# A change to a kernel

A Trainium2 kernel in Tile. Each change is traced through the code before it is run; then its result is given, and at the end why.

## The inputs

From the reference program:

~~~python
D_MODEL = 1024
BATCH = 1
SEQ = 1024
DEPTH = 1
CHUNK = 64
D_MIX = D_MODEL
ATTN_HEADS = 8
ATTN_KV_HEADS = 2
HEAD_DIM = 64
ATTN_GROUP = ATTN_HEADS // ATTN_KV_HEADS
WINDOW = 128
WIN_CHUNKS = WINDOW // CHUNK
BAND = (WIN_CHUNKS + 1) * CHUNK
D_ATTN = ATTN_HEADS * HEAD_DIM
D_KV = ATTN_KV_HEADS * HEAD_DIM
POOL_WINDOWS = (2, 4, 8, 16)
POOL_GROUPS = len(POOL_WINDOWS)
D_POOL = D_MIX - D_ATTN
POOL_GROUP_DIM = D_POOL // POOL_GROUPS
D_IN = D_ATTN + 2 * D_KV + D_POOL
REL_BUCKETS = 32
REL_MAX_DIST = 128
PEER_KEYS = 128
PEER_EXPERTS = PEER_KEYS * PEER_KEYS
PEER_HEADS = 8
PEER_TOPK = 16
PEER_QDIM = 256
PEER_HALF = PEER_QDIM // 2
PEER_TOKEN_BLOCK = 128
EPS = 1e-6
NEG_INF = -1e30
kernel_name = "hybrid_swa_pool_peer_block"
_drawn_inputs = setup_inputs
def setup_inputs(seed: int = 0) -> dict:
    key = jax.random.key(seed)
    ks = jax.random.split(key, 15)
    n = jax.random.normal
    L = DEPTH
    return {
        "x": n(ks[0], (BATCH, SEQ, D_MODEL), jnp.float32),
        "norm1_g": 1.0 + 0.02 * n(ks[1], (L, D_MODEL), jnp.float32),
        "w_in": n(ks[2], (L, D_MODEL, D_IN), jnp.float32) * D_MODEL ** -0.5,
        "q_norm_g": 1.0 + 0.02 * n(ks[3], (L, HEAD_DIM), jnp.float32),
        "k_norm_g": 1.0 + 0.02 * n(ks[4], (L, HEAD_DIM), jnp.float32),
        "attn_sinks": 0.5 * n(ks[5], (L, ATTN_HEADS), jnp.float32),
        "rel_bias": 0.5 * n(ks[6], (REL_BUCKETS, ATTN_HEADS), jnp.float32),
        "pool_w": n(ks[7], (L, POOL_GROUPS, POOL_GROUP_DIM, POOL_GROUP_DIM), jnp.float32) * POOL_GROUP_DIM ** -0.5,
        "pool_scale": 1.0 + 0.02 * n(ks[8], (L, D_POOL), jnp.float32),
        "w_out": n(ks[9], (L, D_MIX, D_MODEL), jnp.float32) * D_MIX ** -0.5,
        "norm2_g": 1.0 + 0.02 * n(ks[10], (L, D_MODEL), jnp.float32),
        "peer_wq": n(ks[11], (L, D_MODEL, PEER_HEADS * PEER_QDIM), jnp.float32) * D_MODEL ** -0.5,
        "peer_subkeys": n(ks[12], (L, PEER_HEADS, 2, PEER_KEYS, PEER_HALF), jnp.float32) * PEER_HALF ** -0.5,
        "peer_u": n(ks[13], (L, PEER_EXPERTS, D_MODEL), jnp.float32) * D_MODEL ** -0.5,
        "peer_v": n(ks[14], (L, PEER_EXPERTS, D_MODEL), jnp.float32) * (PEER_HEADS * PEER_TOPK) ** -0.5,
    }
def setup_inputs(seed=0):
    import zlib
    import numpy as np
    out = dict(_drawn_inputs(seed))
    spreads = {}
    factors = {'norm1_g': 4.596,
     'q_norm_g': 8.0,
     'k_norm_g': 8.0,
     'attn_sinks': 8.0,
     'pool_scale': 15.73,
     'norm2_g': 64.0,
     'rel_bias': 4.738}
    for name, (base, spread) in spreads.items():
        noise = np.random.default_rng([zlib.crc32(name.encode()), seed]).standard_normal(out[name].shape)
        drawn = base * np.exp(spread * noise) if base else spread * noise
        out[name] = __import__('jax').numpy.asarray(drawn.astype(out[name].dtype))
    for name, factor in factors.items():
        out[name] = (out[name] * factor).astype(out[name].dtype)
    return out
~~~

## The kernel

This version passes the check below. Lines that stand in the diff are not repeated here, as marked.

~~~python
from contextlib import ExitStack
import numpy as np
import concourse.bass as bass
# ... lines 4 to 9 stand in the diff
AF = mybir.ActivationFunctionType
OP = mybir.AluOpType
AX = mybir.AxisListType
T, D, P = 1024, 1024, 128
NT = T // P
DC = D // P
HEADS, HD = 8, 64
WINDOWS = (2, 4, 8, 16)
KEYS, PH, TOPK = 128, 8, 16
NEXP = KEYS * KEYS
# ... lines 20 to 29 stand in the diff
    edges = np.array([8, 12, 16, 23, 32, 46, 64, 91])
    large = 7 + (n[:, None] >= edges[None, :]).sum(1)
    bucket = np.where(rel > 0, 16, 0) + np.where(n < 8, n, np.minimum(large, 15))
    hot = (np.arange(32)[:, None] == bucket[None, :]).astype(np.float32)
    t = np.arange(P)
    band = np.zeros((P, 3, 4, P), np.float32)
    for g, w in enumerate(WINDOWS):
        lag = t[None, :] - t[:, None]
        here = (lag >= 0) & (lag < w)
        band[:, 0, g] = here / np.float32(w)
        band[:, 1, g] = ((lag + P) < w) / np.float32(w)
        band[:, 2, g] = here / np.minimum(t + 1, w).astype(np.float32)[None, :]
        for b in (0, 2):
            band[:, b, g] -= np.eye(P, dtype=np.float32)
    iot = np.broadcast_to(np.arange(16, dtype=np.float32)[:, None], (16, 16)).reshape(1, 256)
    return {
        "hot": hot,
# ... lines 47 to 73 stand in the diff
    relb = const("relb", [32, HEADS], a["rel_bias"])
    sinkb = const("sinkb", [P, HEADS], a["sinks"])
    qg = const("qg", [P, HD], a["q_g"])
    kg = const("kg", [P, HD], a["k_g"])
    late = {}
    def late_consts():
        late["band"] = const("band", [P, 3, 4, P], a["band"].rearrange("p (a g t) -> p a g t", a=3, g=4))
        late["poolw"] = const("poolw", [P, 4, P], a["pool_w"].rearrange("g c d -> c g d"))
# ... lines 82 to 98 stand in the diff
        for h in range(HEADS):
            p = ps()
# ... lines 101 to 108 stand in the diff
                                                     ap=[[RW, P], [1, 256]]))
# ... lines 110 to 132 stand in the diff
        V.tensor_tensor(qn.rearrange("p (h d) -> p h d", d=HD), yq.rearrange("p (h d) -> p h d", d=HD),
                        rq[:, 0:8, None].to_broadcast([P, 8, HD]), op=OP.mult)
        kn = W.tile([P, 128], F32, name="kn")
        k3 = kn.rearrange("p (h d) -> p h d", d=HD)
        V.tensor_tensor(k3, ykv[:, :128].rearrange("p (h d) -> p h d", d=HD),
                        rq[:, 8:10, None].to_broadcast([P, 2, HD]), op=OP.mult)
        V.tensor_tensor(k3, k3, gqk[:, None, :].to_broadcast([P, 2, HD]), op=OP.mult)
        yield
        p = ps()
        for g in range(4):
            E.transpose(p[:, g * P:(g + 1) * P], qn[:, g * P:(g + 1) * P], ident)
        qT = W.tile([P, 4, P], F32, name="w2", bufs=6)
        S.activation(qT.rearrange("p g t -> p (g t)"), p, AF.Copy)
        p = ps()
        E.transpose(p[:, :P], kn, ident)
# ... lines 148 to 154 stand in the diff
        kTs = (carry.get("kT"), kT)
        vs = (carry.get("ykv"), ykv)
        for gp in range(2):
            for j in range(2):
                p = ps().rearrange("p (g k) -> p g k", g=2)
                for g in range(2):
                    for b in blks:
                        E.matmul(p[:, g, b * P:(b + 1) * P], qT[j * 64:(j + 1) * 64, 2 * gp + g, :],
                                 kTs[b][j * 64:(j + 1) * 64, :], start=True, stop=True)
                V.scalar_tensor_tensor(prob[:, j, 2 * gp:2 * gp + 2, c0:], p[:, :, c0:], 0.125,
# ... lines 165 to 177 stand in the diff
            S.activation(pr[:, h, :], pr[:, h, :], AF.Exp, bias=neg[:, h:h + 1], accum_out=den[:, h:h + 1])
        yield
        yield
        V.tensor_tensor(den[:, :8], den[:, :8], den[:, 8:16], op=OP.add)
        V.reciprocal(den[:, :8], den[:, :8])
        V.tensor_tensor(pr, pr, den[:, :8, None].to_broadcast([P, 8, 256 - c0]), op=OP.mult)
        yield
        po = ps()
        for j in range(2):
            for b in blks:
                p = ps()
                for g in range(4):
                    E.transpose(p[:, g * P:(g + 1) * P], prob[:, j, g, b * P:(b + 1) * P], ident)
                pT = W.tile([P, 512], F32, name="w2", bufs=6)
                S.activation(pT, p, AF.Copy)
# ... lines 193 to 199 stand in the diff
        ypp = carry.get("yp")
        for g in range(4):
            E.matmul(pd[:, g * P:(g + 1) * P], yp[:, g * P:(g + 1) * P], band[:, 2 if i == 0 else 0, g, :],
                     start=True, stop=(i == 0))
            if i:
                E.matmul(pd[:, g * P:(g + 1) * P], ypp[96:128, g * P:(g + 1) * P], band[96:128, 1, g, :],
                         start=False, stop=True)
        dT = W.tile([P, 512], F32, name="w2", bufs=6)
        S.activation(dT, pd, AF.Copy)
        yield
        pg = ps()
        for g in range(4):
            E.matmul(pg[:, g * P:(g + 1) * P], poolw[:, g, :], dT[:, g * P:(g + 1) * P], start=True, stop=True)
        for g in range(4):
            S.activation(cT[:, 4 + g, :], pg[:, g * P:(g + 1) * P], AF.Copy, scale=pscale[:, g:g + 1])
# ... lines 215 to 220 stand in the diff
        V.tensor_tensor(cand[:, :, :64].rearrange("p h (a b) -> p h a b", a=4),
                        v4[:, :, 0, 0:4, None].to_broadcast([P, PH, 4, 16]),
                        v4[:, :, 1, None, :].to_broadcast([P, PH, 4, 16]), op=OP.add)
        V.tensor_tensor(cand[:, :, 64:].rearrange("p h (a b) -> p h a b", a=12),
                        v4[:, :, 0, 4:, None].to_broadcast([P, PH, 12, 4]),
                        v4[:, :, 1, None, 0:4].to_broadcast([P, PH, 12, 4]), op=OP.add)
        ixf = W.tile([P, PH, 2, 16], F16, name="ixf", bufs=1)
        V.tensor_copy(ixf.rearrange("p h s j -> p (h s j)"), ix.rearrange("p a j -> p (a j)"))
        yield
        best = W.tile([P, PH, 16], F32, name="best", bufs=1)
        pos = W.tile([P, PH, 16], U32, name="pos", bufs=1)
        for h in range(PH):
            top16(cand[:, h, :], best[:, h, :], pos[:, h, :], CW)
            if h % 2:
                yield
        flat = lambda t: t.rearrange("p h r -> p (h r)")
        sh = W.tile([P, 2, 128], U32, name="sh", bufs=1)
        V.tensor_scalar(sh[:, 0, :], flat(pos), 4, None, op0=OP.logical_shift_right)
# ... lines 239 to 256 stand in the diff
                V.tensor_tensor(hit[:, :, :n, :], hit[:, :, :n, :], hit[:, :, n:2 * n, :], op=OP.add)
# ... lines 258 to 431 stand in the diff
    g = {k: np.asarray(v) for k, v in inputs.items()}
    cc = np.ascontiguousarray
    x = g["x"][0]
    order = [h for q in range(4) for h in (q, q + 4)]
    w_in = g["w_in"][0]
    w_q = w_in[:, :512].reshape(D, HEADS, HD)[:, order].reshape(D, 512)
# ... lines 438 to 443 stand in the diff
        "g1": cc(g["norm1_g"][0].reshape(DC, P).T),
        "w_in": cc(np.concatenate([w_q, w_in[:, 512:]], axis=1)),
        "q_g": rep(g["q_norm_g"][0]),
        "k_g": rep(g["k_norm_g"][0]),
        "sinks": rep(g["attn_sinks"][0]),
        "rel_bias": cc(g["rel_bias"]),
        "pool_w": cc(g["pool_w"][0]),
        "pool_scale": cc(g["pool_scale"][0].reshape(4, P).T),
        "w_out": cc(np.concatenate([w_oa, w_out[512:]], axis=0)),
# ... lines 453 to 460 stand in the diff
    a = {k: nc.dram_tensor(k, v.shape, mybir.dt.from_np(v.dtype), kind="ExternalInput").ap()
         for k, v in arrays.items()}
    a["out"] = nc.dram_tensor("out", (T, D), F32, kind="ExternalOutput").ap()
    with tile.TileContext(nc) as tc, ExitStack() as ctx:
        body(tc, ctx, a)
    r = _run(nc, [arrays], core_ids=[0])
    return r.results[0]["out"].reshape(1, T, D)
~~~

## The check

Each version is built for the chip and then run in the instruction-level simulator with its race detector on. The run must end, and the outputs must be finite and agree with the reference within bounds. A version can fail by a data race, a semaphore race, a deadlock, NaN or inf, wrong values, a read of memory that it has not written, or a refusal by the build. The simulator fills memory that was never written with NaN and refuses most reads of bytes that still belong to an earlier tile. Tile gives a tile its slot at its first write; tiles of one tag take their slots in the order in which the code first writes them, while other ready work may be reordered; a deadlock over slots is found when the kernel is built.

## Change 1, to the kernel above

~~~diff
--- before.py
+++ after.py
@@ -4,6 +4,8 @@
 import concourse.tile as tile
 from concourse import mybir
 F32 = mybir.dt.float32
+F32R = mybir.dt.float32r
+BF16 = mybir.dt.bfloat16
 F16 = mybir.dt.float16
 I32 = mybir.dt.int32
 U32 = mybir.dt.uint32
@@ -20,10 +22,20 @@
 EPS = 1e-6
 NEG = -1e30
 LOW = -3.0e38
+COUNTS = (60, 110, 53)
+EARLY = 0.8
 RW = 384
 CW = 112
 GROUP = 2
+GATHERED = (0, 6, 7)
+DENSE = (1, 2, 3, 4, 5)
+ND = len(DENSE)
+DT = ND * P
+NH = DT // 2
 GBUFS = 5
+CHUNK = 4
+TCH = 32
+NTC = DT // TCH
 def shape_consts():
     rel = np.arange(RW) - 255
     n = np.abs(rel)
@@ -47,27 +59,98 @@
         "band": band.reshape(P, 3 * 4 * P),
         "ident": np.eye(P, dtype=np.float32),
         "iot": np.ascontiguousarray(np.broadcast_to(iot, (P, 256))),
+        "iote": np.ascontiguousarray(np.broadcast_to(
+            np.arange(P, dtype=np.float32)[None, :, None], (P, P, 8))).reshape(P, P * 8),
     }
 def body(tc, ctx, a):
     nc = tc.nc
     DR = ctx.enter_context(tc.tile_pool(name="dram", bufs=1, space=bass.MemoryType.DRAM))
     C = ctx.enter_context(tc.tile_pool(name="consts", bufs=1))
     G = ctx.enter_context(tc.tile_pool(name="gather", bufs=GBUFS))
+    PS = ctx.enter_context(tc.tile_pool(name="psum", bufs=1, space=bass.MemoryType.PSUM))
+    V, S, E, Q = nc.vector, nc.scalar, nc.tensor, nc.gpsimd
+    pools = {}
+    def ps():
+        return PS.tile([P, 512], F32, name="ps", bufs=6)
+    x1d = DR.tile([T, D], F32, name="x1d")
+    h2d = DR.tile([T, D], F32, name="h2d")
+    h2Td = DR.tile([ND, P, D], F32, name="h2Td")
+    gd = DR.tile([KEYS // CHUNK, P, NTC, CHUNK, TCH], F32, name="gd")
+    EX = {}
+    out = a["out"]
+    gathers = [(i, s, k) for i in GATHERED for s in range(2) for k in range(128)]
+    tabs = (a["u"], a["v"])
+    st = {"issued": 0, "done": 0, "credit": 0.0}
+    rows = {}
+    def issue(upto):
+        while st["issued"] < min(upto, len(gathers)):
+            i, s, k = gathers[st["issued"]]
+            if i not in EX:
+                return
+            r = G.tile([P, D], F32, name="row")
+            Q.indirect_dma_start(out=r, out_offset=None, in_=tabs[s],
+                                 in_offset=bass.IndirectOffsetOnAxis(ap=EX[i][0][:, k:k + 1], axis=0))
+            rows[st["issued"]] = r
+            st["issued"] += 1
+    def gather_step():
+        n = st["done"]
+        if n >= len(gathers) or gathers[n][0] not in EX:
+            return False
+        i, s, k = gathers[n]
+        if k == 0:
+            tmp = G.tile([P, D], F32, name="row")
+            nc.sync.dma_start(tmp, (x1d if s else h2d)[i * P:(i + 1) * P, :])
+            st["vec"] = PS.tile([P, D], F32, name="vec")
+            S.activation(st["vec"], tmp, AF.Copy)
+            if s == 0:
+                st["act"] = G.tile([P, P], F32, name="act", bufs=2)
+        issue(n + GBUFS - 1)
+        r = rows.pop(n)
+        vec = st["vec"]
+        if s == 0:
+            V.scalar_tensor_tensor(r, r, 1.0, vec, op0=OP.mult, op1=OP.mult, accum_out=st["act"][:, k:k + 1])
+            if k == P - 1:
+                gl = G.tile([P, P], F32, name="act", bufs=2)
+                S.activation(gl, st["act"], AF.Gelu)
+                V.tensor_tensor(gl, gl, EX[i][1], op=OP.mult)
+                st["gl"] = gl
+        else:
+            V.scalar_tensor_tensor(vec, r, st["gl"][:, k:k + 1], vec, op0=OP.mult, op1=OP.add)
+            if k == P - 1:
+                o = G.tile([P, D], F32, name="row")
+                S.activation(o, vec, AF.Copy)
+                nc.sync.dma_start(out[i * P:(i + 1) * P, :], o)
+        st["done"] += 1
+        return True
+    def flow(x):
+        st["credit"] += x
+        while st["credit"] >= 1:
+            st["credit"] -= 1
+            if not gather_step():
+                st["credit"] = 0.0
+    with ExitStack() as c1:
+        front(tc, c1, a, locals())
+    with ExitStack() as c2:
+        back(tc, c2, a, locals())
+    while gather_step():
+        pass
+def front(tc, ctx, a, env):
+    nc = tc.nc
+    C, PS, DR, EX, ps, flow = (env[k] for k in ("C", "PS", "DR", "EX", "ps", "flow"))
+    x1d, h2d, h2Td, gd = (env[k] for k in ("x1d", "h2d", "h2Td", "gd"))
+    V, S, E, Q = nc.vector, nc.scalar, nc.tensor, nc.gpsimd
     W = ctx.enter_context(tc.tile_pool(name="work", bufs=2))
-    PS = ctx.enter_context(tc.tile_pool(name="psum", bufs=8, space=bass.MemoryType.PSUM))
-    ctx.enter_context(tc.manual_schedule())
-    V, S, E, Q = nc.vector, nc.scalar, nc.tensor, nc.gpsimd
-    def ps():
-        return PS.tile([P, 512], F32, name="ps")
-    def const(name, shape, src, dt=F32, eng=None):
-        t = C.tile(shape, dt, name=name)
-        (eng or nc.sync).dma_start(t, src)
+    def const(name, shape, src, dt=F32):
+        t = W.tile(shape, dt, name=name, bufs=1)
+        nc.sync.dma_start(t, src)
         return t
-    def wload(src, name="w"):
-        t = W.tile([P, DC, 512], F32, name="w")
+    def wload(src):
         n = src.shape[1]
+        t = W.tile([P, DC, 256], F32, name="w", bufs=3)
         nc.sync.dma_start(t[:, :, :n], src.rearrange("(c p) n -> p c n", p=P))
         return t
+    def wchunks(src):
+        return [src[:, c:c + 256] for c in range(0, src.shape[1], 256)]
     ident = const("ident", [P, P], a["ident"])
     g1c = const("g1c", [P, DC], a["g1"])
     hot = const("hot", [32, RW], a["hot"])
@@ -82,17 +165,21 @@
         late["pscale"] = const("pscale", [P, 4], a["pool_scale"])
         late["g2b"] = const("g2b", [P, D], a["g2"])
         late["skT"] = const("skT", [P, 2 * PH, KEYS], a["skT"].rearrange("h d n -> d h n"))
-        late["iotf"] = const("iotf", [P, 256], a["iot"])
-        t = C.tile([P, 256], F16, name="iot")
-        V.tensor_copy(t, late["iotf"])
-        late["iot"] = t
-    half = C.tile([P, 16], F32, name="half")
+        f = W.tile([P, D], F32, name="h2", bufs=1)
+        nc.sync.dma_start(f[:, :256], a["iot"])
+        late["iot"] = W.tile([P, 256], F16, name="iot", bufs=1)
+        V.tensor_copy(late["iot"], f[:, :256])
+        f = W.tile([P, D], F32, name="h2", bufs=1)
+        nc.sync.dma_start(f, a["iote"])
+        late["iote"] = W.tile([P, P, 8], BF16, name="iote", bufs=1)
+        V.tensor_copy(late["iote"].rearrange("p e t -> p (e t)"), f)
+    half = W.tile([P, 16], F32, name="half", bufs=1)
     V.memset(half, -0.5)
-    gqk = C.tile([P, HD], F32, name="gqk")
+    gqk = W.tile([P, HD], F32, name="gqk", bufs=1)
     V.tensor_mul(gqk, qg, kg)
-    bias = C.tile([P, HEADS, 256], F32, name="bias")
+    bias = W.tile([P, HEADS, 256], F32, name="bias", bufs=1)
     def make_bias():
-        rep = W.tile([P, D], F32, name="junk", bufs=1)[0:32, :].rearrange("p (h n) -> p h n", h=HEADS)
+        rep = W.tile([P, 2048], F32, name="prob", bufs=1)[0:32, :D].rearrange("p (h n) -> p h n", h=HEADS)
         for h in range(HEADS):
             V.tensor_copy(rep[:, h, :], relb[:, h:h + 1].to_broadcast([32, P]))
         skew = DR.tile([HEADS, P * (RW + 1)], F32, name="skew")
@@ -101,8 +188,7 @@
             E.matmul(p[:, :RW], rep[:, h, :], hot, start=True, stop=True)
             tr = W.tile([P, 512], F32, name="w2", bufs=6)
             S.activation(tr[:, :RW], p[:, :RW], AF.Copy)
-            nc.sync.dma_start(
-                skew[h].rearrange("(p c) -> p c", c=RW + 1)[:, :RW], tr[:, :RW])
+            nc.sync.dma_start(skew[h].rearrange("(p c) -> p c", c=RW + 1)[:, :RW], tr[:, :RW])
         for h in range(HEADS):
             src = skew[h]
             nc.sync.dma_start(bias[:, h, :], bass.AP(tensor=src.tensor, offset=src.offset + 127,
@@ -110,23 +196,19 @@
         V.memset(bias[0:64, :, 192:256], NEG)
         V.memset(bias[64:128, :, 0:64], NEG)
     def rpow(ss, n, scale):
-        r = W.tile([P, 16], F32, name="rs", bufs=8)
+        r = W.tile([P, 16], F32, name="rs", bufs=10)
         V.tensor_scalar(r[:, :n], ss, scale, EPS, op0=OP.mult, op1=OP.add)
-        r2 = W.tile([P, 16], F32, name="rs", bufs=8)
+        r2 = W.tile([P, 16], F32, name="rs", bufs=10)
         Q.tensor_tensor(r2[:, :n], r[:, :n], half[:, :n], op=OP.pow)
         return r2
-    x_nat = a["x"]
-    h2d = DR.tile([T, D], F32, name="h2d")
-    x1d = DR.tile([T, D], F32, name="x1d")
     carry = {}
-    EX = {}
-    def attn(i, rstd, yq, ykv, yp, xt):
-        sq = W.tile([P, D], F32, name="junk", bufs=1)[:, :640]
+    def attn(i, yq, ykv, yp):
+        sq = W.tile([P, 2048], F32, name="prob", bufs=1)
         S.activation(sq[:, :512], yq, AF.Square)
-        S.activation(sq[:, 512:], ykv[:, :128], AF.Square)
-        yield
-        ss = W.tile([P, 16], F32, name="rs", bufs=8)
-        V.tensor_reduce(ss[:, :10], sq.rearrange("p (h d) -> p h d", d=HD), AX.X, OP.add)
+        S.activation(sq[:, 512:640], ykv[:, :128], AF.Square)
+        yield
+        ss = W.tile([P, 16], F32, name="rs", bufs=10)
+        V.tensor_reduce(ss[:, :10], sq[:, :640].rearrange("p (h d) -> p h d", d=HD), AX.X, OP.add)
         rq = rpow(ss[:, :10], 10, 1.0 / HD)
         yield
         qn = W.tile([P, 512], F32, name="w2", bufs=6)
@@ -148,7 +230,7 @@
         kT = W.tile([P, P], F32, name="kT", bufs=3)
         S.activation(kT, p[:, :P], AF.Copy)
         yield
-        prob = W.tile([P, 2, 4, 256], F32, name="prob", bufs=1)
+        prob = W.tile([P, 2048], F32, name="prob", bufs=1).rearrange("p (j g k) -> p j g k", j=2, g=4)
         b4 = bias.rearrange("p (j g) k -> p j g k", j=2)
         c0 = 128 if i == 0 else 0
         blks = (1,) if i == 0 else (0, 1)
@@ -165,13 +247,13 @@
                                        b4[:, j, 2 * gp:2 * gp + 2, c0:], op0=OP.mult, op1=OP.add)
                 yield
         pr = prob.rearrange("p j g k -> p (j g) k")[:, :, c0:]
-        mx = W.tile([P, 16], F32, name="rs", bufs=8)
+        mx = W.tile([P, 16], F32, name="rs", bufs=10)
         V.tensor_reduce(mx[:, :8], pr, AX.X, OP.max)
         V.tensor_tensor(mx[:, :8], mx[:, :8], sinkb, op=OP.max)
-        neg = W.tile([P, 16], F32, name="rs", bufs=8)
+        neg = W.tile([P, 16], F32, name="rs", bufs=10)
         V.tensor_scalar(neg[:, :8], mx[:, :8], -1.0, None, op0=OP.mult)
         V.tensor_tensor(neg[:, 8:16], sinkb, mx[:, :8], op=OP.subtract)
-        den = W.tile([P, 16], F32, name="rs", bufs=8)
+        den = W.tile([P, 16], F32, name="rs", bufs=10)
         yield
         S.activation(den[:, 8:16], neg[:, 8:16], AF.Exp)
         for h in range(8):
@@ -193,7 +275,7 @@
                 E.matmul(po[j * 64:(j + 1) * 64, :], vs[b][:, 128 + j * 64:128 + (j + 1) * 64], pT,
                          start=(b == blks[0]), stop=(b == 1))
                 yield
-        cT = W.tile([P, DC, P], F32, name="cT", bufs=GROUP)
+        cT = W.tile([P, DC, P], F32, name="T8", bufs=6)
         S.activation(cT[:, 0:4, :].rearrange("p g t -> p (g t)"), po, AF.Copy)
         band, poolw, pscale = late["band"], late["poolw"], late["pscale"]
         pd = ps()
@@ -215,6 +297,88 @@
         carry["kT"], carry["ykv"], carry["yp"] = kT, ykv, yp
         carry["cT", i] = cT
         yield
+    def stage1(tiles):
+        xs, xts, rs = {}, {}, {}
+        for i in tiles:
+            xs[i] = W.tile([P, D], F32, name="x", bufs=GROUP + 1)
+            nc.sync.dma_start(xs[i], a["x"][i * P:(i + 1) * P, :])
+            xts[i] = W.tile([P, DC, P], F32, name="T8", bufs=6)
+            nc.sync.dma_start(xts[i], a["xT"].rearrange("(c p) t -> p c t", p=P)[:, :, i * P:(i + 1) * P])
+        wi = wchunks(a["w_in"])
+        wt = [wload(wi[0]), wload(wi[1])]
+        for i in tiles:
+            junk = W.tile([P, 2048], F32, name="prob", bufs=1)[:, :D]
+            ss = W.tile([P, 16], F32, name="rs", bufs=10)
+            S.activation(junk, xs[i], AF.Square, accum_out=ss[:, :1])
+            for d in range(DC):
+                S.activation(xts[i][:, d, :], xts[i][:, d, :], AF.Copy, scale=g1c[:, d:d + 1])
+            r = rpow(ss[:, :1], 1, 1.0 / D)
+            rs[i] = W.tile([P, 1], F32, name="rstd", bufs=2 * GROUP)
+            V.tensor_copy(rs[i], r[:, :1])
+            yield
+        if tiles[0] == 0:
+            make_bias()
+            late_consts()
+        Y = {i: (W.tile([P, 512], F32, name="yq", bufs=GROUP), W.tile([P, 256], F32, name="ykv", bufs=GROUP + 1),
+                 W.tile([P, 512], F32, name="yp", bufs=GROUP + 1)) for i in tiles}
+        where = ((0, 0), (0, 256), (1, 0), (2, 0), (2, 256))
+        for c in range(5):
+            w = wt.pop(0)
+            for i in tiles:
+                p = ps()
+                for d in range(DC):
+                    E.matmul(p[:, :256], xts[i][:, d, :], w[:, d, :], start=(d == 0), stop=(d == DC - 1))
+                b, o = where[c]
+                S.activation(Y[i][b][:, o:o + 256], p[:, :256], AF.Copy, scale=rs[i])
+                yield
+            if c + 2 < 5:
+                wt.append(wload(wi[c + 2]))
+        wo = wchunks(a["w_out"])
+        wt = [wload(wo[0]), wload(wo[1])]
+        for i in tiles:
+            yield from attn(i, *Y[i])
+        cTs = {i: carry.pop(("cT", i)) for i in tiles}
+        for c in range(4):
+            w = wt.pop(0)
+            for i in tiles:
+                p = ps()
+                for k in range(DC):
+                    E.matmul(p[:, :256], cTs[i][:, k, :], w[:, k, :], start=(k == 0), stop=(k == DC - 1))
+                yield
+                V.tensor_tensor(xs[i][:, c * 256:(c + 1) * 256], p[:, :256], xs[i][:, c * 256:(c + 1) * 256],
+                                op=OP.add)
+            if c + 2 < 4:
+                wt.append(wload(wo[c + 2]))
+        for m, i in enumerate(tiles):
+            nc.sync.dma_start(x1d[i * P:(i + 1) * P, :], xs[i])
+            junk = W.tile([P, 2048], F32, name="prob", bufs=1)[:, :D]
+            ss = W.tile([P, 16], F32, name="rs", bufs=10)
+            S.activation(junk, xs[i], AF.Square, accum_out=ss[:, :1])
+            yield
+            r = rpow(ss[:, :1], 1, 1.0 / D)
+            yield
+            h2 = W.tile([P, D], F32, name="h2", bufs=1)
+            V.scalar_tensor_tensor(h2, xs[i], r[:, 0:1], late["g2b"], op0=OP.mult, op1=OP.mult)
+            if i in GATHERED:
+                nc.sync.dma_start(h2d[i * P:(i + 1) * P, :], h2)
+            yield
+            h2T = W.tile([P, DC, P], F32, name="T8", bufs=6)
+            for hf in range(2):
+                p = ps()
+                for d in range(4):
+                    E.transpose(p[:, d * P:(d + 1) * P], h2[:, (hf * 4 + d) * P:(hf * 4 + d + 1) * P], ident)
+                S.activation(h2T[:, hf * 4:hf * 4 + 4, :], p.rearrange("p (d t) -> p d t", d=4), AF.Copy)
+            if i in DENSE:
+                nc.sync.dma_start(h2Td[DENSE.index(i)], h2T.rearrange("p c t -> p (c t)"))
+            carry["h2T", i] = h2T
+            yield
+    def top16(src, val, ind, n):
+        V.max(val[:, 0:8], src)
+        V.max_index(ind[:, 0:8], val[:, 0:8], src)
+        rest = W.tile([P, 128], F32, name="rest", bufs=2)
+        V.match_replace(rest[:, :n], val[:, 0:8], src, LOW)
+        V.max(val[:, 8:16], rest[:, :n])
+        V.max_index(ind[:, 8:16], val[:, 8:16], rest[:, :n])
     def topk(i, vv, ix):
         v4 = vv.rearrange("p (h s) j -> p h s j", s=2)
         cand = W.tile([P, PH, CW], F32, name="cand", bufs=1)
@@ -239,18 +403,17 @@
         V.tensor_scalar(sh[:, 1, :], flat(pos), 2, None, op0=OP.logical_shift_right)
         ij = W.tile([P, 2, 128], F16, name="ij", bufs=1)
         V.scalar_tensor_tensor(ij[:, 0, :], sh[:, 1, :], -12.0, sh[:, 0, :], op0=OP.add, op1=OP.max)
-        st = W.tile([P, 128], F32, name="st", bufs=1)
-        V.tensor_scalar(st, ij[:, 0, :], 4.0, 48.0, op0=OP.mult, op1=OP.add)
-        V.scalar_tensor_tensor(st, ij[:, 0, :], 16.0, st, op0=OP.mult, op1=OP.min)
-        V.tensor_tensor(ij[:, 1, :], flat(pos), st, op=OP.subtract)
-        yield
-        iot = late["iot"]
-        e12 = W.tile([P, 2, 128], F16, name="e12", bufs=1)
+        tm = W.tile([P, 128], F32, name="tm", bufs=1)
+        V.tensor_scalar(tm, ij[:, 0, :], 4.0, 48.0, op0=OP.mult, op1=OP.add)
+        V.scalar_tensor_tensor(tm, ij[:, 0, :], 16.0, tm, op0=OP.mult, op1=OP.min)
+        V.tensor_tensor(ij[:, 1, :], flat(pos), tm, op=OP.subtract)
+        yield
+        e12 = W.tile([P, 2, 128], F32, name="e12", bufs=1)
         for s in range(2):
             hit = W.tile([P, PH, 16, 16], F16, name="hit", bufs=1)
             sel = ij[:, s, :].rearrange("p (h r) -> p h r", h=PH)
             V.tensor_tensor(hit, sel[:, :, None, :].to_broadcast([P, PH, 16, 16]),
-                            iot.rearrange("p (i r) -> p i r", i=16)[:, None, :, :].to_broadcast([P, PH, 16, 16]),
+                            late["iot"].rearrange("p (i r) -> p i r", i=16)[:, None, :, :].to_broadcast([P, PH, 16, 16]),
                             op=OP.is_equal)
             V.tensor_tensor(hit, hit, ixf[:, :, s, :, None].to_broadcast([P, PH, 16, 16]), op=OP.mult)
             for n in (8, 4, 2):
@@ -258,174 +421,226 @@
             V.tensor_tensor(e12[:, s, :].rearrange("p (h r) -> p h r", h=PH), hit[:, :, 0, :], hit[:, :, 1, :],
                             op=OP.add)
             yield
-        idx = W.tile([P, 128], I32, name="idx", bufs=NT)
-        V.scalar_tensor_tensor(idx, e12[:, 0, :], float(KEYS), e12[:, 1, :], op0=OP.mult, op1=OP.add)
-        gate = W.tile([P, PH, 16], F32, name="gate", bufs=NT)
+        keep = i in GATHERED
+        gate = (C if keep else W).tile([P, PH, 16], F32, name=f"gate{i}" if keep else "gate", bufs=1)
         V.tensor_tensor(gate, best, best[:, :, 0:1].to_broadcast([P, PH, 16]), op=OP.subtract)
+        if keep:
+            idx = C.tile([P, 128], I32, name=f"idx{i}", bufs=1)
+            V.scalar_tensor_tensor(idx, e12[:, 1, :], float(KEYS), e12[:, 0, :], op0=OP.mult, op1=OP.add)
         yield
         S.activation(gate, gate, AF.Exp)
         yield
-        sm = W.tile([P, 16], F32, name="rs", bufs=8)
+        sm = W.tile([P, 16], F32, name="rs", bufs=10)
         V.tensor_reduce(sm[:, :8], gate, AX.X, OP.add)
         V.reciprocal(sm[:, :8], sm[:, :8])
         V.tensor_tensor(gate, gate, sm[:, :8, None].to_broadcast([P, PH, 16]), op=OP.mult)
-        EX[i] = (idx, gate.rearrange("p h r -> p (h r)"))
-        yield
-    def top16(src, val, ind, n):
-        V.max(val[:, 0:8], src)
-        V.max_index(ind[:, 0:8], val[:, 0:8], src)
-        rest = W.tile([P, 128], F32, name="rest", bufs=2)
-        V.match_replace(rest[:, :n], val[:, 0:8], src, LOW)
-        V.max(val[:, 8:16], rest[:, :n])
-        V.max_index(ind[:, 8:16], val[:, 8:16], rest[:, :n])
-    def phase_a(tiles):
-        n = len(tiles)
-        xs, xts, rs = {}, {}, {}
-        for i in tiles:
-            xs[i] = W.tile([P, D], F32, name="x", bufs=GROUP)
-            nc.sync.dma_start(xs[i], x_nat[i * P:(i + 1) * P, :])
-            xts[i] = W.tile([P, DC, P], F32, name="xT", bufs=GROUP)
-            nc.sync.dma_start(xts[i], a["xT"].rearrange("(c p) t -> p c t", p=P)[:, :, i * P:(i + 1) * P])
-        wts = {}
-        wts[0] = wload(a["w_in"][:, 0:512])
-        for i in tiles:
-            junk = W.tile([P, D], F32, name="junk", bufs=1)
-            ss = W.tile([P, 16], F32, name="rs", bufs=8)
-            S.activation(junk, xs[i], AF.Square, accum_out=ss[:, :1])
-            r = rpow(ss[:, :1], 1, 1.0 / D)
-            rs[i] = W.tile([P, 1], F32, name="rstd", bufs=2 * GROUP)
-            V.tensor_copy(rs[i], r[:, :1])
-            yield
-        if tiles[0] == 0:
-            make_bias()
-            late_consts()
-        Y = {i: [None] * 3 for i in tiles}
-        names = ("yq", "ykv", "yp")
-        widths = (512, 256, 512)
-        starts = (0, 512, 768)
-        for c in range(3):
-            w = wts[c]
-            if c < 2:
-                wts[c + 1] = wload(a["w_in"][:, starts[c + 1]:starts[c + 1] + widths[c + 1]])
-            for d in range(DC):
-                V.tensor_scalar(w[:, d, :widths[c]], w[:, d, :widths[c]], g1c[:, d:d + 1], None, op0=OP.mult)
-                if d % 2:
-                    yield
-            for i in tiles:
-                p = ps()
-                for d in range(DC):
-                    E.matmul(p[:, :widths[c]], xts[i][:, d, :], w[:, d, :widths[c]], start=(d == 0), stop=(d == DC - 1))
-                y = W.tile([P, widths[c]], F32, name=names[c], bufs=GROUP + (c > 0))
-                S.activation(y, p[:, :widths[c]], AF.Copy, scale=rs[i])
-                Y[i][c] = y
-                yield
-        wo = [wload(a["w_out"][:, 0:512]), wload(a["w_out"][:, 512:])]
-        for i in tiles:
-            yield from attn(i, rs[i], *Y[i], xs[i])
-        for i in tiles:
-            cT = carry.pop(("cT", i))
-            for hf in range(2):
-                p = ps()
-                for k in range(DC):
-                    E.matmul(p, cT[:, k, :], wo[hf][:, k, :], start=(k == 0), stop=(k == DC - 1))
-                yield
-                V.tensor_tensor(xs[i][:, hf * 512:(hf + 1) * 512], p, xs[i][:, hf * 512:(hf + 1) * 512], op=OP.add)
-            nc.sync.dma_start(x1d[i * P:(i + 1) * P, :], xs[i])
-            yield
-        h2T = W.tile([P, DC, GROUP * P], F32, name="h2T", bufs=1)
-        wq = {0: wload(a["wq"][:, 0:512]), 1: wload(a["wq"][:, 512:1024])}
-        for m, i in enumerate(tiles):
-            junk = W.tile([P, D], F32, name="junk", bufs=1)
-            ss = W.tile([P, 16], F32, name="rs", bufs=8)
-            S.activation(junk, xs[i], AF.Square, accum_out=ss[:, :1])
-            yield
-            r = rpow(ss[:, :1], 1, 1.0 / D)
-            yield
-            h2 = W.tile([P, D], F32, name="h2", bufs=1)
-            V.scalar_tensor_tensor(h2, xs[i], r[:, 0:1], late["g2b"], op0=OP.mult, op1=OP.mult)
-            nc.sync.dma_start(h2d[i * P:(i + 1) * P, :], h2)
-            yield
-            for hf in range(2):
-                p = ps()
-                for d in range(4):
-                    E.transpose(p[:, d * P:(d + 1) * P], h2[:, (hf * 4 + d) * P:(hf * 4 + d + 1) * P], ident)
-                S.activation(h2T[:, hf * 4:hf * 4 + 4, m * P:(m + 1) * P], p.rearrange("p (d t) -> p d t", d=4), AF.Copy)
-            yield
+        if keep:
+            EX[i] = (idx, gate.rearrange("p h r -> p (h r)"))
+        else:
+            p = ps()
+            for s in range(2):
+                E.transpose(p[:, s * P:(s + 1) * P], e12[:, s, :], ident)
+            E.transpose(p[:, 2 * P:3 * P], gate.rearrange("p h r -> p (h r)"), ident)
+            ekT = W.tile([P, 2, P], BF16, name="ekT", bufs=3)
+            S.activation(ekT.rearrange("p s t -> p (s t)"), p[:, :2 * P], AF.Copy)
+            gT = W.tile([P, P], F32, name="gT", bufs=3)
+            S.activation(gT, p[:, 2 * P:3 * P], AF.Copy)
+            carry["G", i] = (ekT, gT)
+        yield
+    def stage2(tiles):
+        wqs = wchunks(a["wq"])
+        wt = [wload(wqs[0]), wload(wqs[1])]
         vv = {i: W.tile([P, 2 * PH, 16], F32, name="vv", bufs=GROUP) for i in tiles}
         ix = {i: W.tile([P, 2 * PH, 16], U32, name="ix", bufs=GROUP) for i in tiles}
-        for c in range(4):
-            qT = W.tile([P, 4, GROUP * P], F32, name="qT2", bufs=1)
-            w = wq[c]
-            for u in range(4):
-                p = ps()
-                for d in range(DC):
-                    E.matmul(p[:, :n * P], w[:, d, u * P:(u + 1) * P], h2T[:, d, :n * P],
-                             start=(d == 0), stop=(d == DC - 1))
-                S.activation(qT[:, u, :n * P], p[:, :n * P], AF.Copy)
-                yield
-            if c + 2 < 4:
-                wq[c + 2] = wload(a["wq"][:, (c + 2) * 512:(c + 3) * 512])
+        for c in range(8):
+            qT = W.tile([P, 2, GROUP, P], F32, name="w2", bufs=6)
+            w = wt.pop(0)
+            p = ps()
+            for u in range(2):
+                for m, i in enumerate(tiles):
+                    for d in range(DC):
+                        E.matmul(p[:, (u * 2 + m) * P:(u * 2 + m + 1) * P], w[:, d, u * P:(u + 1) * P],
+                                 carry["h2T", i][:, d, :], start=(d == 0), stop=(d == DC - 1))
+                yield
+            S.activation(qT.rearrange("p u m t -> p (u m t)"), p, AF.Copy)
+            if c + 2 < 8:
+                wt.append(wload(wqs[c + 2]))
+            yield
+            p = ps()
             for m, i in enumerate(tiles):
-                p = ps()
-                for u in range(4):
-                    E.matmul(p[:, u * KEYS:(u + 1) * KEYS], qT[:, u, m * P:(m + 1) * P],
-                             late["skT"][:, c * 4 + u, :], start=True, stop=True)
-                sc = W.tile([P, 4, KEYS], F32, name="sc", bufs=2)
-                S.activation(sc.rearrange("p u n -> p (u n)"), p, AF.Copy)
-                yield
-                for u in range(4):
-                    top16(sc[:, u, :], vv[i][:, c * 4 + u, :], ix[i][:, c * 4 + u, :], KEYS)
+                for u in range(2):
+                    E.matmul(p[:, (m * 2 + u) * KEYS:(m * 2 + u + 1) * KEYS], qT[:, u, m, :],
+                             late["skT"][:, c * 2 + u, :], start=True, stop=True)
+            sc = W.tile([P, 512], F32, name="w2", bufs=6)
+            S.activation(sc, p, AF.Copy)
+            yield
+            for m, i in enumerate(tiles):
+                for u in range(2):
+                    top16(sc[:, (m * 2 + u) * KEYS:(m * 2 + u + 1) * KEYS], vv[i][:, c * 2 + u, :],
+                          ix[i][:, c * 2 + u, :], KEYS)
                     yield
         for i in tiles:
             yield from topk(i, vv[i], ix[i])
-    out = a["out"]
-    gathers = [(i, s, k) for i in range(NT) for s in range(2) for k in range(128)]
-    rows = {}
-    state = {"n": 0}
-    tabs = (a["u"], a["v"])
-    def issue(upto):
-        while state["n"] < min(upto, len(gathers)):
-            i, s, k = gathers[state["n"]]
-            r = G.tile([P, D], F32, name="row")
-            Q.indirect_dma_start(out=r, out_offset=None, in_=tabs[s],
-                                 in_offset=bass.IndirectOffsetOnAxis(ap=EX[i][0][:, k:k + 1], axis=0))
-            rows[state["n"]] = r
-            state["n"] += 1
+    def gates(i):
+        j = DENSE.index(i)
+        ekT, gT = carry["G", i]
+        for q in range(P // TCH):
+            sg = W.tile([P, KEYS, TCH], F32, name="stage", bufs=1)
+            for r in range(TCH // 8):
+                t0 = q * TCH + r * 8
+                ob = []
+                for s in range(2):
+                    o = W.tile([P, P, 8], BF16, name=f"ob{s}", bufs=1)
+                    V.tensor_tensor(o, ekT[:, s, None, t0:t0 + 8].to_broadcast([P, P, 8]), late["iote"],
+                                    op=OP.is_equal)
+                    ob.append(o.rearrange("p e t -> p t e"))
+                yield
+                o1 = W.tile([P, 8, P], F32, name="of1", bufs=1)
+                S.activation(o1, ob[0], AF.Copy)
+                o2 = W.tile([P, 8, P], F32, name="of2", bufs=1)
+                V.tensor_tensor(o2, ob[1], gT[:, t0:t0 + 8, None].to_broadcast([P, 8, P]), op=OP.mult)
+                yield
+                for h in range(2):
+                    p = ps()
+                    for t in range(4):
+                        E.matmul(p[:, t * KEYS:(t + 1) * KEYS], o1[:, h * 4 + t, :], o2[:, h * 4 + t, :],
+                                 start=True, stop=True)
+                    S.activation(sg[:, :, r * 8 + h * 4:r * 8 + h * 4 + 4], p.rearrange("p (t e) -> p e t", t=4),
+                                 AF.Copy)
+                yield
+            nc.sync.dma_start(gd[:, :, j * (P // TCH) + q].rearrange("c p e t -> p c (e t)"),
+                              sg.rearrange("p (c e) t -> p c (e t)", e=CHUNK))
+            yield
+    def chain(gens):
+        for g in gens:
+            yield from g
+    def merge(parts, tick):
+        parts = [[g, n, 0] for g, n in parts]
+        total = max(n for _, n, _ in parts)
+        for s in range(total):
+            for part in parts:
+                while part[2] * total < (s + 1) * part[1]:
+                    part[2] += 1
+                    next(part[0], None)
+            flow(tick)
+        for part in parts:
+            for _ in part[0]:
+                pass
     groups = [list(range(g, g + GROUP)) for g in range(0, NT, GROUP)]
-    for _ in phase_a(groups[0]):
-        pass
-    steps = 256 * GROUP
-    gen = None
-    made = 0
-    for n, (i, s, k) in enumerate(gathers):
-        if n % steps == 0:
-            g = n // steps
-            gen = phase_a(groups[g + 1]) if g + 1 < len(groups) else iter(())
-            made = 0
-        pos = n % steps
-        while made < (pos + 1) * 150 // int(steps * 0.93) and next(gen, "end") != "end":
-            made += 1
-        if pos > int(steps * 0.96):
-            for _ in gen:
-                pass
-        if s == 0 and k == 0:
-            h2 = W.tile([P, D], F32, name="gh2", bufs=1)
-            nc.scalar.dma_start(h2, h2d[i * P:(i + 1) * P, :])
-            acc = W.tile([P, D], F32, name="acc", bufs=1)
-            nc.scalar.dma_start(acc, x1d[i * P:(i + 1) * P, :])
-            act = W.tile([P, 128], F32, name="act")
-        issue(n + GBUFS)
-        r = rows.pop(n)
-        if s == 0:
-            V.scalar_tensor_tensor(r, r, 1.0, h2, op0=OP.mult, op1=OP.mult, accum_out=act[:, k:k + 1])
-            if k == 127:
-                gl = W.tile([P, 128], F32, name="gl")
-                S.activation(gl, act, AF.Gelu)
-                V.tensor_tensor(gl, gl, EX[i][1], op=OP.mult)
-        else:
-            V.scalar_tensor_tensor(acc, r, gl[:, k:k + 1], acc, op0=OP.mult, op1=OP.add)
-            if k == 127:
-                nc.sync.dma_start(out[i * P:(i + 1) * P, :], acc)
+    n1, n2, ng = COUNTS
+    with tc.manual_schedule():
+        merge([(stage1(groups[0]), n1)], 0)
+        for k in range(len(groups)):
+            parts = [(stage2(groups[k]), n2)]
+            if k + 1 < len(groups):
+                parts.append((stage1(groups[k + 1]), n1))
+            if k:
+                ds = [i for i in groups[k - 1] if i in DENSE]
+                if ds:
+                    parts.append((chain([gates(i) for i in ds]), ng * len(ds)))
+            merge(parts, EARLY)
+def back(tc, ctx, a, env):
+    nc = tc.nc
+    PS, ps, flow, st, gathers = (env[k] for k in ("PS", "ps", "flow", "st", "gathers"))
+    x1d, h2Td, gd, out = (env[k] for k in ("x1d", "h2Td", "gd", "out"))
+    V, S, E, Q = nc.vector, nc.scalar, nc.tensor, nc.gpsimd
+    B = ctx.enter_context(tc.tile_pool(name="dense", bufs=1, reuse_waits="tile"))
+    ctx.enter_context(tc.manual_schedule())
+    NCH = KEYS // CHUNK
+    raw, us, vs, gts = {}, {}, {}, {}
+    def load(kind, b):
+        t = B.tile([P, D], F32, name="raw", bufs=3)
+        nc.sync.dma_start(t, (a["uT"][b].rearrange("p c e -> p (c e)") if kind == "u"
+                              else a["v"][b * KEYS:(b + 1) * KEYS, :]))
+        raw[kind, b] = t
+    def split(kind, b):
+        t = raw.pop((kind, b))
+        hi = B.tile([P, D], F32R, name=kind + "h", bufs=2 if kind == "u" else CHUNK)
+        lo = B.tile([P, D], F32R, name=kind + "l", bufs=2 if kind == "u" else CHUNK)
+        S.activation(hi, t, AF.Copy)
+        Q.tensor_tensor(lo, t, hi, op=OP.subtract)
+        (us if kind == "u" else vs)[b] = (hi, lo)
+    def gload(c):
+        g = B.tile([P, NTC, CHUNK, TCH], F32, name="g", bufs=2)
+        nc.sync.dma_start(g.rearrange("p n e t -> p (n e t)"), gd[c].rearrange("p n e t -> p (n e t)"))
+        gts[c] = g
+    hh = B.tile([P, DC, DT], F32R, name="hh")
+    hl = B.tile([P, DC, DT], F32R, name="hl")
+    acc = B.tile([P, ND, D], F32, name="acc")
+    for j in range(ND):
+        t = B.tile([P, D], F32, name="raw", bufs=3)
+        nc.sync.dma_start(t, h2Td[j])
+        t3 = t.rearrange("p (c n) -> p c n", c=DC)
+        S.activation(hh[:, :, j * P:(j + 1) * P], t3, AF.Copy)
+        V.tensor_tensor(hl[:, :, j * P:(j + 1) * P], t3, hh[:, :, j * P:(j + 1) * P], op=OP.subtract)
+    gload(0)
+    load("u", 0)
+    split("u", 0)
+    for j, i in enumerate(DENSE):
+        nc.sync.dma_start(acc[:, j, :], x1d[i * P:(i + 1) * P, :])
+    ws = {}
+    rate = (len(gathers) - st["done"]) / (KEYS * 12.0)
+    pace = lambda us_: flow(rate * us_)
+    def u_block(b):
+        if b + 1 < KEYS:
+            load("u", b + 1)
+        load("v", b)
+        uh, ul = (t.rearrange("p (c e) -> p c e", c=DC) for t in us.pop(b))
+        if b % CHUNK == 0 and b // CHUNK + 1 < NCH:
+            gload(b // CHUNK + 1)
+        pa = []
+        for n in range(2):
+            p = ps()
+            for k, (l, r) in enumerate(((uh, hh), (uh, hl), (ul, hh))):
+                for d in range(DC):
+                    E.matmul(p[:, :NH], l[:, d, :], r[:, d, n * NH:(n + 1) * NH],
+                             start=(k == 0 and d == 0), stop=(k == 2 and d == DC - 1))
+            pa.append(p)
+        pace(2)
+        if b + 1 < KEYS:
+            split("u", b + 1)
+        g = gts[b // CHUNK]
+        wr = B.tile([P, DT], F32, name="wr", bufs=2)
+        wh = B.tile([P, DT], F32R, name="wh", bufs=CHUNK + 1)
+        wl = B.tile([P, DT], F32R, name="wl", bufs=CHUNK + 1)
+        hn = NTC // 2
+        for n in range(2):
+            S.activation(pa[n][:, :NH], pa[n][:, :NH], AF.Gelu)
+        pace(1)
+        for n in range(2):
+            V.tensor_tensor(wr[:, n * NH:(n + 1) * NH].rearrange("p (n t) -> p n t", t=TCH),
+                            pa[n][:, :NH].rearrange("p (n t) -> p n t", t=TCH),
+                            g[:, n * hn:(n + 1) * hn, b % CHUNK, :], op=OP.mult)
+        split("v", b)
+        S.activation(wh, wr, AF.Copy)
+        pace(3)
+        V.tensor_tensor(wl, wr, wh, op=OP.subtract)
+        ws[b] = (wh, wl)
+    def v_chunk(c):
+        blocks = range(c * CHUNK, (c + 1) * CHUNK)
+        for j in range(ND):
+            for hf in range(2):
+                p = ps()
+                for m, b in enumerate(blocks):
+                    wh, wl = ws[b]
+                    vh, vl = vs[b]
+                    for k, (l, r) in enumerate(((wh, vh), (wl, vh), (wh, vl))):
+                        E.matmul(p, l[:, j * P:(j + 1) * P], r[:, hf * 512:(hf + 1) * 512],
+                                 start=(m == 0 and k == 0), stop=(m == CHUNK - 1 and k == 2))
+                pace(2.4)
+                V.tensor_tensor(acc[:, j, hf * 512:(hf + 1) * 512], p, acc[:, j, hf * 512:(hf + 1) * 512], op=OP.add)
+        for b in blocks:
+            ws.pop(b)
+            vs.pop(b)
+        gts.pop(c)
+    for c in range(NCH):
+        for b in range(c * CHUNK, (c + 1) * CHUNK):
+            u_block(b)
+            if b % CHUNK == 0 and c:
+                v_chunk(c - 1)
+    v_chunk(NCH - 1)
+    for j, i in enumerate(DENSE):
+        nc.sync.dma_start(out[i * P:(i + 1) * P, :], acc[:, j, :])
 def kernel(**inputs):
     import concourse.bacc as _bacc
     from concourse.bass_utils import run_bass_kernel_spmd as _run
@@ -438,6 +653,8 @@
     w_out = g["w_out"][0]
     w_oa = w_out[:512].reshape(HEADS, HD, D)[order].reshape(512, D)
     rep = lambda v: cc(np.broadcast_to(v.reshape(1, -1), (P, v.size)))
+    u4 = g["peer_u"][0].reshape(KEYS, KEYS, D)
+    v4 = g["peer_v"][0].reshape(KEYS, KEYS, D)
     arrays = {
         "x": cc(x),
         "xT": cc(x.T),
@@ -453,8 +670,9 @@
         "g2": rep(g["norm2_g"][0]),
         "wq": cc(g["peer_wq"][0]),
         "skT": cc(g["peer_subkeys"][0].reshape(2 * PH, KEYS, P).transpose(0, 2, 1)),
-        "u": cc(g["peer_u"][0]),
-        "v": cc(g["peer_v"][0]),
+        "u": cc(u4.transpose(1, 0, 2).reshape(NEXP, D)),
+        "v": cc(v4.transpose(1, 0, 2).reshape(NEXP, D)),
+        "uT": cc(u4.reshape(KEYS, KEYS, DC, P).transpose(1, 3, 2, 0)),
     }
     arrays.update(shape_consts())
     nc = _bacc.Bacc("TRN2", target_bir_lowering=False, num_devices=1)
~~~

### Trace

1. Hunks, in order.
- Constants: `F32R`, `BF16`, `CHUNK = 4`, `TCH = 32`, `DENSE` (5 tiles), `DT = 640`, `NH = 320`, `NTC = 20`.
- `body`: new `iote`; `PS` becomes tag `ps` (6 slots) plus `vec` [P,1024]; DRAM `x1d`, `h2d`, `h2Td`, `gd`; gather machine on G tags `row` (5) and `act` (2).
- `front`: constants move into W; `w` becomes [P,8,256] with 3 slots; `prob` absorbs `junk`; `T8` (6) holds xT, cT and h2T; `rs` gets 10.
- `stage1`, `stage2`, `topk`: 256-column weight chunks; expert indices kept as fp32; `ekT`, `gT`.
- `gates`: one-hot matmuls into `stage`, stored to `gd`.
- `merge`: interleaves generators under `manual_schedule`.
- `back`: pool B, float32r splits, `u_block`, `v_chunk`.
- Host: `u` and `v` reordered, new `uT`.

2. PSUM. `ps` is [P,512] F32, one bank, times 6. `vec` is 4096 bytes, two banks, `bufs=1`. Total 8 banks, exactly the number the Trainium skill's PSUM page gives. `V.scalar_tensor_tensor(vec, r, gl[:, k:k + 1], vec, ...)` has one tensor input from PSUM and an fp32 output, which that page allows. `po` holds one slot during attention beside short-lived ones. Closed.

3. SBUF in front, in bytes per partition.
- Constants with bias, h2, iot, iote, half, gqk: 38320. `w` 24576, `prob` 8192, `w2` 12288, `rs` 640, `kT` 1536, `T8` 24576, `x` 12288, `rstd` 16, `yq` 4096, `ykv` 3072, `yp` 6144, `kn` 1024, `vv` and `ix` 4096.
- `cand` 3584, `ixf`, `best`, `pos` 1536, `sh` 1024, `ij` 512, `tm` 512, `e12` 1024, `hit` 4096, `gate` 512, `rest` 1024, `ekT` and `gT` 3072, `stage` 16384, `ob0` and `ob1` 4096, `of1` and `of2` 8192.
- The sum is about 186430. G is 5*4096 + 1024 = 21504; C is 3*1024 = 3072. The total is about 211010 against about 212,800. Padding of the few tiny tiles adds about 130. It fits narrowly.
- Pool B: raw 12288, u pair 16384, v pair 32768, g 20480, hh and hl 40960, acc 20480, wr 5120, wh and wl 25600, together 174080; with G and C 198656. It fits.

4. Index meaning. `u4.transpose(1, 0, 2)` puts expert (e1,e2) at row e2*128+e1, and `idx` is `e12[:, 1]*128 + e12[:, 0]`. `uT[b]` is [P, DC, e1] for e2 = b, and `v[b*KEYS:...]` has the same e1 rows. In `gates`, `o1` is one-hot in e1 and `o2` in e2 times the gate, so the PSUM result is partition e1, column e2. `sg[:, e2, t]` goes to `gd[c, p, n, e, t]` with e2 = 4c+e, read as `g[:, n, b % CHUNK, :]`. Values up to 127 are exact in bf16. No wrong value here.

5. Gather ring. At n=0, `tmp` takes one `row` slot and `issue(4)` takes four: five. At n=1, row 4 takes `tmp`'s slot, already read into `vec`. At n=128, rows 126..130 are the last five, so the new `tmp` takes row 126's slot, consumed. `o` at k=127 likewise takes that of a row already consumed. `act` and `gl` alternate over two slots. Closed by `issue(n + GBUFS - 1)`.

6. `T8`: h2T of group k+1 is written after the slots of h2T of group k are free. Stage2's last read of them is in its trip c=7, near its 58th yield, step 58 of 110; stage1 writes h2T near yield 58 of 60, step about 106. Closed. `x` has 3 slots and is reused a whole stage later.

7. Tag `w`: does it ask for more than three at once? Stage2 holds B0 and B1, and stage1 asks for A0 and A1. A1 waits for B0, whose u=1 matmuls are written later. For the matmuls alone this is safe: when a stream's chunk is consumed, at most two earlier ones of the other stream are open. But the load sits on the sync queue with others behind it. Attention keeps two `w_out` chunks unread, so `wload(wqs[c + 2])` waits for B(c+1), about seven stage2 segments later. Behind it may come the `gd` store, which `stage` with `bufs=1` needs before its next write by ScalarE. If sync and ScalarE keep the written order, ScalarE stops, attention's transposes need ScalarE, and TensorE never reaches B(c+1). The exact alignment depends on hidden yields, and on how far a ready DMA may pass a waiting one. Possible, not settled.

8. Back, v slots. `vh` and `vl` have `CHUNK` = 4 slots. The calls are `u_block(b)` and then `if b % CHUNK == 0 and c: v_chunk(c - 1)`. Blocks 0, 1, 2 and 3 run `split("v", b)` and fill four slots. Then `u_block(4)` runs, and its `split("v", 4)` writes a fifth `vh` before `v_chunk(0)` is written at all. The first of the four is block 0, read by every one of `v_chunk(0)`'s 10 (j, hf) groups. So `S.activation(hi, t, AF.Copy)` for block 4 waits for matmuls written after it.

9. Can those matmuls finish in the meantime? The order in `u_block(4)` is: V's `wr` products, `split("v", 4)` on S, `S.activation(wh, wr, ...)`, then `V.tensor_tensor(wl, wr, wh, ...)`. The Trainium skill's PSUM page says ScalarE and VectorE queues are strict FIFO. Within `manual_schedule`, taken as the written order, S stands at `hi`, so `wh` of block 4 is not written; V then stands at `wl` of block 4.

10. TensorE goes on to `v_chunk(0)`, needing wh, wl, vh and vl of blocks 0..3, all present. Each group takes `p = ps()` and is released by `V.tensor_tensor(acc..., p, ...)`, which stands behind `wl` on V. The `ps` tag has six slots, and pa of block 4 is free because its products precede the split. Groups 1 to 6 fill them; group 7 needs an add from V. Block 0's `vh` is read until group 10, so it is not released.

11. The cycle: TensorE group 7 waits for V's first acc add; V waits at `wl(4)` for `wh(4)`; S waits at `hi(4)` for a `vh` slot; that slot waits for TensorE group 10. `wh` and `wl` themselves have `CHUNK + 1` = 5, so the fifth block was provided for there, while `vh` and `vl` lack it. Other V work from `pace` does not release `ps`.

12. Would a reordering save it? Only if the acc adds passed `wl(4)` on VectorE, or `wh(4)` passed `hi(4)` on ScalarE, although the block is under `manual_schedule`. How strictly that mode holds the order is not shown in the code.

13. Remaining: the u pair has 2 slots, and `split("u", b + 1)` comes after block b's matmuls; b-1 is done. `raw` has 3 with reads in order. `g` has 2: `gload(2)` in `u_block(4)` takes chunk 0's slot, read last in `u_block(3)`. Closed.

14. Weighing. Space, PSUM, indices and the gather ring close. The slot cycle over `vh` at block 4 follows from the written order and recurs at every chunk boundary; the `w` load blocking of step 7 is a second, less certain route to the same class. The forecast is a deadlock over slots, found when the kernel is built, unless the scheduler moves the adds ahead.

Verdict before the run: it deadlocks (chance of passing: 27 in 100).

### Result

The version deadlocked.

~~~text
DeadlockException: Deadlock detected!
Tile vh_8771 (needed by I-8773, InstActivation from kernel.py::560) is waiting for a slot of tag 'vh' (without tag= or offset=, a tile's tag is its name) of pool 'dense' (bufs=4); all of that tag's slots are held by vh_8445, vh_8526, vh_8607, vh_8688.
Tile raw_9038 (needed by I-9039, InstDMACopy from kernel.py::553) is waiting for a slot of tag 'raw' (without tag= or offset=, a tile's tag is its name) of pool 'dense' (bufs=3); all of that tag's slots are held by raw_8701, raw_8957, raw_8959.
Tile ps_8886 (needed by I-8887, InstMatmult from kernel.py::628) is waiting for a slot of tag 'ps' (without tag= or offset=, a tile's tag is its name) of pool 'psum' (bufs=6); all of that tag's slots are held by ps_8782, ps_8801, ps_8815, ps_8834, ps_8853, ps_8872.
If the tiles on a line above must be live at the same time, raise bufs= for their tag or give some of them another tag.
  line 682, in kernel: with tile.TileContext(nc) as tc, ExitStack() as ctx:
~~~

## Trying a fix

Steps 8 to 11 found it: `vh_8771` is block 4's `hi`, the holders `vh_8445` to `vh_8688` are blocks 0 to 3, and the six `ps` holders are `v_chunk(0)`'s first groups, with `ps_8886` the seventh. `raw_9038` is stuck behind them. A fifth `v` slot is needed.

~~~diff
--- before.py
+++ after.py
@@ -556,6 +556,6 @@
     def split(kind, b):
         t = raw.pop((kind, b))
-        hi = B.tile([P, D], F32R, name=kind + "h", bufs=2 if kind == "u" else CHUNK)
-        lo = B.tile([P, D], F32R, name=kind + "l", bufs=2 if kind == "u" else CHUNK)
+        hi = B.tile([P, D], F32R, name=kind + "h", bufs=2 if kind == "u" else CHUNK + 1)
+        lo = B.tile([P, D], F32R, name=kind + "l", bufs=2 if kind == "u" else CHUNK + 1)
         S.activation(hi, t, AF.Copy)
         Q.tensor_tensor(lo, t, hi, op=OP.subtract)
~~~

Block 4 gets its own `vh` and `vl`; block 5 reuses block 0's, whose last reads in `v_chunk(0)` are written earlier, and later chunks repeat this. Two more 4096-byte slots raise 198656 to 206848 bytes, below about 212,800. Slots for `g`, `wh` and `wl` already suffice. Remaining risk lies in what the stopped build hid: races, or values from the float32r splits. Passing is likely. Chance of passing: 85 in 100.

The patched version passed the check.

The pass confirms that five slots for `vh` and `vl` break the cycle and that the build hides no second fault that the check can see; nothing was run on a chip. The patch cures the fault for the check and keeps block 4's split ahead of `v_chunk(0)`. It gives up 8192 bytes per partition. Writing `v_chunk(c - 1)` before `u_block(b)` is another place to mend, at the price of that order; it was not run.

## Why change 1 failed

The deciding rule comes from the code and the message: a slot is free only after its tile's last access, here that of its last reader, and under `manual_schedule` that reader needed, through the `ps` slots and the adds on VectorE, work that stood behind the waiting write. Nothing protected these lines before the change, because pool `dense`, `u_block` and `v_chunk` came with it; the earlier kernel consumed each gathered row in the same trip that popped it.

On a chip. The build stops while the instructions are being ordered, so no program exists and nothing reaches a chip.

The trace in hindsight. Steps 8 to 11 decided it, and step 10's count of `ps` holds. Step 6 is false in "near yield 58 of 60, step about 106": for a later group the yields are 64 (2 + 10 + 36 + 8 + 8), and the first `h2T` is written after 59 of them, about step 109; its closing still holds. The sums of step 3 recount right. Step 12's doubt is settled: `manual_schedule` did not move the adds or `wh(4)` ahead. Step 7 named a second route, the shared `w` tag, resting on a guess about the sync queue; its "hidden yields" is false, since the kernel and the diff together print every yield. The patched version leaves that tag alone and passes, so the route does not close.

To carry over. When a software-pipelined loop writes block b+1 of a chunk before the consumer of the previous chunk, count the slots of every tag that consumer reads: with `bufs` equal to the chunk size, the extra block's write waits for the consumer. That is a deadlock where the consumer in turn needs work held behind that write; then write the consumer first, give the tag one more slot, or move the needed work ahead of the write.
